# A change to a kernel

A Trainium2 kernel in Tile. Each change is traced through the code before it is run; then its result is given, and at the end why.

## The inputs

From the reference program:

~~~python
D_MODEL = 1024
BATCH = 1
SEQ = 1024
DEPTH = 1
DEC_BATCH = 1
DEC_SEQ = 64
PAST_LEN = 1024
CHUNK = 64
N_PREV_CHUNKS = 8
BAND_PAST = N_PREV_CHUNKS * CHUNK
BAND = BAND_PAST + CHUNK
HEAD_DIM = 64
H_A = 8
H_B = 8
WIDTH_A = H_A * HEAD_DIM
WIDTH_B = H_B * HEAD_DIM
MIX_WIDTH = WIDTH_A + WIDTH_B
IN_COLS = 3 * WIDTH_A + 3 * WIDTH_B + H_B
REL_CLIP = 128
Q_BLOCK = 128
N_MEM = 256
H_M = 4
HEAD_DIM_M = D_MODEL // H_M
D_FF = 2816
CONV_W = 3
EPS = 1e-6
kernel_name = "hybrid_chunk_band_fox_stream_step"
_drawn_inputs = setup_inputs
def setup_inputs(seed: int = 0) -> dict:
    key = jax.random.key(seed)
    ks = jax.random.split(key, 32)
    f32 = jnp.float32
    L = DEPTH
    la = min(BAND_PAST, PAST_LEN)
    def nrm(k, shape, scale=1.0):
        return jax.random.normal(k, shape, f32) * scale
    def gain(k, shape):
        return 1.0 + 0.1 * nrm(k, shape)
    return {
        'x_prompt': nrm(ks[0], (BATCH, SEQ, D_MODEL)),
        'x_sample': nrm(ks[1], (DEC_BATCH, DEC_SEQ, D_MODEL)),
        'cache_a_k': nrm(ks[2], (L, DEC_BATCH, la, H_A, HEAD_DIM)),
        'cache_a_v': nrm(ks[3], (L, DEC_BATCH, la, H_A, HEAD_DIM)),
        'cache_b_k': nrm(ks[4], (L, DEC_BATCH, PAST_LEN, H_B, HEAD_DIM)),
        'cache_b_v': nrm(ks[5], (L, DEC_BATCH, PAST_LEN, H_B, HEAD_DIM)),
        'cache_b_logf': jax.nn.log_sigmoid(3.0 + nrm(ks[6], (L, DEC_BATCH, PAST_LEN, H_B))),
        'cache_mem_k': nrm(ks[7], (L, DEC_BATCH, N_MEM, H_M, HEAD_DIM_M)),
        'cache_mem_v': nrm(ks[8], (L, DEC_BATCH, N_MEM, H_M, HEAD_DIM_M)),
        'state_conv': nrm(ks[9], (L, DEC_BATCH, CONV_W - 1, D_FF)),
        'mem_prompt': nrm(ks[10], (BATCH, N_MEM, D_MODEL)),
        'w_in': nrm(ks[11], (L, D_MODEL, IN_COLS), D_MODEL ** -0.5),
        'b_f': 3.0 + 0.1 * nrm(ks[12], (L, H_B)),
        'g_qa': gain(ks[13], (L, HEAD_DIM)),
        'g_ka': gain(ks[14], (L, HEAD_DIM)),
        'rel_bias': nrm(ks[15], (L, H_A, 2 * REL_CLIP + 1), 0.1),
        'g_qb': gain(ks[16], (L, HEAD_DIM)),
        'g_kb': gain(ks[17], (L, HEAD_DIM)),
        'w_o': nrm(ks[18], (L, MIX_WIDTH, D_MODEL), MIX_WIDTH ** -0.5),
        'g_norm1': gain(ks[19], (L, D_MODEL)),
        'g_norm2': gain(ks[20], (L, D_MODEL)),
        'g_mem': gain(ks[21], (L, D_MODEL)),
        'w_mq': nrm(ks[22], (L, D_MODEL, D_MODEL), D_MODEL ** -0.5),
        'w_mkv': nrm(ks[23], (L, D_MODEL, 2 * D_MODEL), D_MODEL ** -0.5),
        'g_mq': gain(ks[24], (L, HEAD_DIM_M)),
        'g_mk': gain(ks[25], (L, HEAD_DIM_M)),
        'w_mo': nrm(ks[26], (L, D_MODEL, D_MODEL), D_MODEL ** -0.5),
        'g_norm3': gain(ks[27], (L, D_MODEL)),
        'w_up': nrm(ks[28], (L, D_MODEL, 2 * D_FF), D_MODEL ** -0.5),
        'w_conv': nrm(ks[29], (L, CONV_W, D_FF), CONV_W ** -0.5),
        'b_conv': nrm(ks[30], (L, D_FF), 0.02),
        'w_down': nrm(ks[31], (L, D_FF, D_MODEL), D_FF ** -0.5),
    }
def setup_inputs(seed=0):
    import zlib
    import numpy as np
    out = dict(_drawn_inputs(seed))
    spreads = {}
    factors = {'cache_b_logf': 2.864,
     'g_qa': 7.228,
     'rel_bias': 8.0,
     'g_norm2': 4.99,
     'g_mq': 4.36,
     'b_conv': 5.477}
    for name, (base, spread) in spreads.items():
        noise = np.random.default_rng([zlib.crc32(name.encode()), seed]).standard_normal(out[name].shape)
        drawn = base * np.exp(spread * noise) if base else spread * noise
        out[name] = __import__('jax').numpy.asarray(drawn.astype(out[name].dtype))
    for name, factor in factors.items():
        out[name] = (out[name] * factor).astype(out[name].dtype)
    return out
~~~

## The kernel

This version passes the check below. Parts that the changes do not touch are left out, as marked.

~~~python
from contextlib import ExitStack
import concourse.bass as bass
import concourse.tile as tile
from concourse import mybir
from concourse._compat import with_exitstack
F32 = mybir.dt.float32
F32R = mybir.dt.float32r
ACT = mybir.ActivationFunctionType
ALU = mybir.AluOpType
AX = mybir.AxisListType
PSUM = bass.MemoryType.PSUM
DRAM = bass.MemoryType.DRAM
P = 128
T = 1024
S = 64
N = T + S
D = 1024
KT = 8
NT = T // P
NF = 22
PAIRS = (0, 1, 2, 3, 4, 5, 6, 7)
SAMPLES = (4, 7, 5, 6, 0, 1, 3, 2)
SLOW = 7
LEFT = (0, 0, 0, 15)
PER = (4, 8, 9, 12, 6, 5, 6, 0, 0)
STAGE, MIXES = 4, 8
EPS = 1e-6
NEG = -1e30
# ... lines 29 to 34 stand in the diff
    act, dve, pool, pe = nc.scalar, nc.vector, nc.gpsimd, nc.tensor
    def f32(ap):
        return ap.bitcast(F32)
    act.preload_act_table_set("natural_log_exp_and_others")
    const = ctx.enter_context(tc.tile_pool(name="const", bufs=1, side="left"))
    dram = ctx.enter_context(tc.tile_pool(name="dram", bufs=1, space=DRAM))
# ... lines 41 to 44 left out
    gcol = const.tile([P, 4, KT], F32, name="gcol")
# ... lines 46 to 57 left out
    def rsq(pl, ms, out, n, rows=P):
# ... lines 59 to 61 left out
        act.activation(y, y, ACT.Exp, scale=-0.5)
        dve.tensor_tensor(a, ms, y, op=ALU.mult)
        dve.scalar_tensor_tensor(a, a, -0.5, y, op0=ALU.mult, op1=ALU.mult)
        dve.scalar_tensor_tensor(out, a, 1.5, y, op0=ALU.add, op1=ALU.mult)
    small = ctx.enter_context(tc.tile_pool(name="small", bufs=1, side="left"))
# ... lines 67 to 69 left out
    flog = small.tile([P, 9, 8], F32, name="flog")
    ctok = small.tile([P, NT, 8], F32, name="ctok")
    stok = small.tile([P, 4], F32, name="stok")
    msum, rmem, emem = (small.tile([P, 2], F32, name=x) for x in ("msum", "rmem", "emem"))
# ... lines 74 to 80 stand in the diff
    def bank(tag):
        return ps.tile([P, 512], F32, name=tag, bufs=1 if tag in ("tq", "O") else 2)
    left = ExitStack()
    xp = left.enter_context(tc.tile_pool(name="xp", bufs=1, side="left"))
    wp = left.enter_context(tc.tile_pool(name="wp", bufs=1, side="left"))
    x2 = [xp.tile([P, KT, T], F32R, name=f"x{n}") for n in ("hi", "lo")]
    xs = xp.tile([P, KT, 2, S], F32R, name="xs")
    def load_w(p, k):
        nw = 392 if p == 0 else 384
        raw = wp.tile([P, 392], F32, name="wraw", bufs=4)
        nc.sync.dma_start(raw[:, :nw], i["w0"][k] if p == 0 else i["w1"][p - 1, k])
        return raw
    def split_w(p, k, raw):
        nw = 392 if p == 0 else 384
        hi = wp.tile([P, 392], F32R, name="whi", bufs=12)
        lo = wp.tile([P, 392], F32R, name="wlo", bufs=12)
# ... lines 97 to 111 left out
        dve.tensor_scalar(msum, msum, EPS, None, op0=ALU.add)
        rsq(wk, msum, rmem, 2)
        dve.tensor_scalar(emem, msum, EPS, None, op0=ALU.mult)
# ... lines 115 to 119 left out
    def stats_end(t0, t1):
        ms = wk.tile([P, 9], F32, name="ms1", bufs=2)
# ... lines 122 to 128 left out
            raw = f32(wk.tile([P, 4, 2, P], F32R, name=("pth", "ptl")[z], bufs=2)).rearrange("p k a t -> p k (a t)")
# ... lines 130 to 134 left out
        dst = [xs[:, k, a] for a in range(2)] if c == 4 else [a[:, k, c * 256:(c + 1) * 256] for a in x2]
        split_x(*dst, raw[:, k % 4], k)
    def columns(c, z, raw=None):
        raw = raw or load_x(c, z)
# ... lines 139 to 148 left out
        raw = wa.tile([P, T], F32, name="bias", bufs=2)[:, :784].rearrange("p (k c) -> p k c", k=2)
# ... lines 150 to 167 left out
        def __init__(self):
            self.kh = wa.tile([P, 2, 256], F32R, name="kh", bufs=5)
            self.kl = wa.tile([P, 2, 256], F32R, name="kl", bufs=5)
            self.v = wa.tile([P, 2, 2, 2, 64], F32R, name="v", bufs=5)
            self.q = wa.tile([P, 2, 256], F32R, name="q", bufs=2)
    groups = {}
    def squares(src, rows):
        sq = wk.tile([P, 256], F32, name="sq", bufs=2)
# ... lines 176 to 193 left out
    def gained(hi, lo, src, g, rows=slice(0, P)):
        act.activation(hi, src, ACT.Copy, scale=g)
        dve.scalar_tensor_tensor(lo, src[rows], g[rows], f32(hi[rows]), op0=ALU.mult, op1=ALU.subtract)
# ... lines 197 to 207 left out
    def place(main, subs):
        for n, f in enumerate(main):
            f()
            for at, g in subs:
                if at == n:
                    g()
# ... lines 214 to 223 left out
        raw = wa.tile([P, 256], F32, name="qkraw", bufs=2)
        act.copy(raw, pj[:, 0:256])
        sq = squares(pj[:, 0:256], P)
# ... lines 227 to 262 left out
        sq = squares(sm[:, 0:256], S)
# ... lines 264 to 286 left out
        act.activation(z, z, ACT.Exp, scale=-1.0)
# ... lines 288 to 299 left out
        for c0 in range(0, 9, 4):
# ... lines 301 to 308 left out
        for n, dst in ((T, negc), (N, negs)):
# ... lines 310 to 344 left out
    mixes = {}
    class Attn:
        def __init__(self, p, g, h):
            self.p, self.g, self.h = p, g, h
            self.lo = max(0, 2 * g - 4) if p < 4 else 0
# ... lines 350 to 369 left out
            sp = ps.tile([P, 2, 512], F32, name="S", bufs=1).rearrange("p a b -> p (a b)")
# ... lines 371 to 403 left out
                hi = wk.tile([P, 4, 2, P], F32R, name="pth", bufs=2)
                lo = wk.tile([P, 4, 2, P], F32R, name="ptl", bufs=2)
# ... lines 406 to 442 left out
    todo, late, turns, ends, extra, held = [], [], [], [], [], []
    def substeps(slow=False):
        sc = todo[0].scores() if todo else []
# ... lines 446 to 449 left out
        first = held[:]
# ... lines 451 to 486 left out
        subs = substeps()
# ... lines 488 to 495 left out
    left = ExitStack()
    mp = left.enter_context(tc.tile_pool(name="mp", bufs=1, side="left"))
    kmd = dram.tile([4, 2, P, 256], F32, name="kmd")
    vmd = dram.tile([2, P, T], F32, name="vmd")
    mem = [mp.tile([P, KT, 256], F32R, name=f"m{n}") for n in ("hi", "lo")]
# ... lines 501 to 503 left out
        raw = wk.tile([P, N], F32, name="s", bufs=4)[:, :1024].rearrange("p (k t) -> p k t", k=4)
# ... lines 505 to 508 left out
        raw = mp.tile([P, 4, 256], F32, name="mwraw", bufs=2)
# ... lines 510 to 512 left out
        raw = wraw[n, y // 2][:, 2 * (y % 2):2 * (y % 2) + 2]
        hi = mp.tile([P, 2, 256], F32R, name="mwhi", bufs=6)
        lo = mp.tile([P, 2, 256], F32R, name="mwlo", bufs=6)
# ... lines 516 to 532 left out
        rows_ = slice(t * P, (t + 1) * P)
# ... lines 534 to 537 left out
            sq = wk.tile([P, 256], F32, name="sq", bufs=2)
# ... lines 539 to 556 left out
    class Sample:
        def __init__(self, p):
            self.p = p
            self.ctx = 512 if p < 4 else T
            self.nc = self.ctx // 512
            self.ck, self.cv = (i["cak"], i["cav"]) if p < 4 else (i["cbk"], i["cbv"])
# ... lines 563 to 624 left out
            sp = ps.tile([P, 2, 512], F32, name="S", bufs=1)
# ... lines 626 to 650 left out
            hi = wk.tile([P, 4, 2, P], F32R, name="pth", bufs=2)[:, :, c % 2]
            lo = wk.tile([P, 4, 2, P], F32R, name="ptl", bufs=2)[:, :, c % 2]
# ... lines 653 to 657 left out
        def sum(self, c):
            last = c == self.nc
            if c == 0:
                self.op = ps.tile([P, 2, P], F32, name="O", bufs=1).rearrange("p a b -> p (a b)")
            rows_, n = (S, 1) if last else (P, 4)
# ... lines 663 to 668 left out
                t = wk.tile([P, 64], F32, name="st", bufs=2)
# ... lines 670 to 674 left out
        def out(self):
            tq = bank("PT").rearrange("p (a b) -> p a b", a=4)
# ... lines 677 to 680 left out
    line = []
# ... lines 682 to 710 left out
    assert not (todo or late or turns or ends)
    heads.close()
    rest = ExitStack()
    mq = rest.enter_context(tc.tile_pool(name="mq", bufs=1, side="right"))
    smix = mq.tile([P, 8, S], F32, name="smix")
# ... lines 716 to 725 stand in the diff
        def fetch(self):
            while len(self.raws) < 3 and self.n + len(self.raws) < len(srcs):
                raw = self.pl.tile([P, 4, P], F32, name="raw", bufs=3)
                nc.sync.dma_start(raw, srcs[self.n + len(self.raws)])
                self.raws.append(raw)
        def upto(self, n):
            while self.n < min(n, len(srcs)):
                raw = self.raws.pop(0)
# ... lines 734 to 748 stand in the diff
                pe.matmul(out()[:, :cn], w[a][:, k % 4], x[b][k][:, c0:c0 + cn], start=k == 0 and n == 0, stop=k == KT - 1 and n == 2)
            if end and k % 4 == 3:
                stream.done(j + k // 4)
        return [lambda k=k: piece(k) for k in range(KT)]
# ... lines 753 to 759 stand in the diff
            return self.t
    mixr = []
    first = [Product(2 * m, mixr, c, c == 2) for m, c in ((0, 0), (0, 1))]
    def parts(pl, name):
        return [[pl.tile([P, N + 4], F32R, name=f"{name}{x}{k}")[:, :N] for k in range(KT)] for x in range(2)]
# ... lines 765 to 774 stand in the diff
        raws = {}
        def load_mix(k):
            raws[k] = stage.tile([P, T], F32, name="mraw", bufs=STAGE)
            nc.sync.dma_start(raws[k], mixd[k])
        def split_mix(k):
            act.copy(mixr[0][k][:, 0:T], raws[k])
            dve.tensor_tensor(mixr[1][k][:, 0:T], raws[k], f32(mixr[0][k][:, 0:T]), op=ALU.subtract)
# ... lines 782 to 787 left out
        return ha, [lambda k=k: split_load(k) for k in range(KT)], x
    old, mixes_todo, ha = [], [], None
    todo = first[:]
    for x in range(len(samples) + 1):
        if not line and ha is None:
            ha, mixes_todo, early_x = open_left()
        cur = samples[x] if x < len(samples) else None
        nxt = samples[x + 1] if x + 1 < len(samples) else None
# ... lines 796 to 802 left out
        subs = new[:1] + old[:1] + new[1:2] + old[1:2] + new[2:3] + old[2:-1] + new[3:] + fin[:1] + old[-1:] + fin[1:]
# ... lines 804 to 817 left out
    for k in range(KT):
        act.copy(mixr[0][k][:, T:N], smix[:, k])
        dve.tensor_tensor(mixr[1][k][:, T:N], smix[:, k], f32(mixr[0][k][:, T:N]), op=ALU.subtract)
    rest.close()
    right.close()
    x1d = dram.tile([8, P, N], F32, name="x1d")
    xd = dram.tile([8, P, N], F32, name="x2d")
    hb = ctx.enter_context(tc.tile_pool(name="hb", bufs=1, side="right"))
# ... lines 826 to 838 stand in the diff
        r = deferred[:]
        deferred.clear()
        return r
    def project(j, x, order, firsts, res, out, nxt, gi, accs, after):
        acc = [row(tag) for tag in accs]
        for n, (m, c) in enumerate(order):
            c0, cn = CHUNKS[c]
            xr = row("qhi", 768)
            xr, xo = xr[:, 0:cn], xr[:, 384:384 + cn]
            if firsts and n == 0:
                xr = early_x
            else:
                nc.sync.dma_start(xr, res[m, :, c0:c0 + cn])
            if n < len(firsts):
                g = firsts[n]
            else:
                g = Product(j + 2 * m, x, c, c == 2, "PT" if firsts and n < 4 else "pj")
            yield g
            g = g.t[:, :cn]
            dve.tensor_tensor(xo, g, xr, op=ALU.add)
            nc.sync.dma_start(out[m, :, c0:c0 + cn], xo)
            hi, lo = (nxt[z][m][:, c0:c0 + cn] for z in range(2))
            act.activation(hi, xo, ACT.Copy, scale=gcol[:, gi, m:m + 1])
            dve.scalar_tensor_tensor(lo, xo, gcol[:, gi, m:m + 1], f32(hi), op0=ALU.mult, op1=ALU.subtract)
            if m == 0:
                act.activation(acc[c][:, :cn], xo, ACT.Square, scale=1.0 / 32)
            else:
                sq = row("qlo", cn)
                act.activation(sq, xo, ACT.Square, scale=1.0 / 32)
                pool.tensor_tensor(acc[c][:, :cn], acc[c][:, :cn], sq, op=ALU.add)
            if m == KT - 1:
                deferred.append((4, lambda c=c: after(c, acc[c])))
# ... lines 871 to 877 stand in the diff
        for t in range(3):
            rows = min(P, cn - t * P)
            pe.matmul(st[:rows, t], acc[:, t * P:t * P + rows], ones[:, 0:2], start=True, stop=True)
            dve.tensor_scalar(e2[:rows, 3 * c + t:3 * c + t + 1], st[:rows, t, 0:1], EPS, EPS, op0=ALU.add, op1=ALU.mult)
    for n, g in enumerate(project(0, mixr, ORDER, first, i["xT"], x1d, h2, 1, ("kSh", "kSl", "vSh"), after_o)):
        if n > 1 or g in todo:
            place(g.pieces, take())
# ... lines 885 to 891 stand in the diff
            return (kmd if what[1] == "P" else i["cmk"])[h].rearrange("d p t -> p d t")
        return (vmd if what[1] == "P" else i["cmv"])[:, :, h * 256:(h + 1) * 256].rearrange("b p d -> p b d")
    def load_kv(h, what):
        kvraw[h, what] = f32(tmp("kvraw", [P, 2, 256]))
        nc.sync.dma_start(kvraw[h, what], kv_src(h, what))
    def split_kv(h, what):
        raw = kvraw.pop((h, what))
        kv[h, what] = [tmp(what + x, [P, 2, 256]) for x in "hl"]
        act.copy(kv[h, what][0], raw)
        pool.tensor_tensor(kv[h, what][1], raw, f32(kv[h, what][0]), op=ALU.subtract)
    class Mem:
        def __init__(self, h, c):
            self.h, self.c = h, c
            self.c0, self.cn = CHUNKS[c]
            self.rows = [min(P, self.cn - t * P) for t in range(3)]
            self.parts = [(0, 384, "P")] if c < 2 else [(0, 256, "P"), (256, 320, "S")]
        def query(self):
# ... lines 909 to 912 left out
            for d in range(2):
                g = Product(16 + 4 * h + 2 * d, h2, self.c, self.c == 2)
                def end(d=d, g=g):
# ... lines 916 to 924 left out
        def norm(self):
            st = bank("PT").rearrange("p (t z) -> p t z", z=2)
            ms = pl.tile([P, 3], F32, name="ms", bufs=2)
# ... lines 928 to 939 left out
                self.sp = ps.tile([P, 2, 512], F32, name="S", bufs=1)
# ... lines 941 to 962 left out
        def turn(self, t):
# ... lines 964 to 969 left out
            if t == 2:
                for b in range(2):
                    act.copy(self.p2[0][:, b, :cn], self.pts[b][:, :cn])
                    dve.tensor_tensor(self.p2[1][:, b, :cn], self.pts[b][:, :cn], f32(self.p2[0][:, b, :cn]), op=ALU.subtract)
        def value(self, d):
            op = bank(("O", "tq")[d])
            for a0, a1, which in self.parts:
                v = kv[self.h, "v" + which]
                n = 0
                for b in range(2):
# ... lines 980 to 988 stand in the diff
            r += [(0, lambda: v.value(0)), (1, lambda: v.value(1))]
        if u:
            r += [(2, lambda: u.score(0)), (4, lambda: u.score(1)), (5, u.norm), (6, lambda: u.score(2)),
                  (8, lambda: u.soft(0)), (8, lambda: u.soft(1)), (9, lambda: u.soft(2)),
                  (11, lambda: u.turn(0)), (12, lambda: u.turn(1)), (13, lambda: u.turn(2))]
        return r
    mems = [Mem(h, c) for h in range(4) for c in range(3)]
    KINDS = ("kP", "vP", "kS", "vS")
# ... lines 997 to 999 left out
    for n, u in enumerate(mems):
        h, c = u.h, u.c
        a, b = (mems[n - 1] if n else None), (mems[n - 2] if n > 1 else None)
        subs = attending(a, b) + take()
        def move(h, what):
            split_kv(h, what)
            x = kinds.index((h, what)) + 2
            if x < len(kinds):
                load_kv(*kinds[x])
        if c == 0:
            subs.append((8, lambda: move(h, "kP")))
        elif c == 1:
            subs += [(5, lambda: move(h, "vP")), (14, lambda: move(h, "kS"))]
# ... lines 1013 to 1087 stand in the diff
            for j in range(1, 3):
# ... lines 1089 to 1132 stand in the diff
def in_order(tc):
    last = {}
    for ins in list(tc.nc.cur_bb.bb.instructions):
        engine = str(ins.engine).split(".")[-1]
        if ins.outs and engine in last:
            out = getattr(ins.outs[0], "bass_ap", None)
            if out is not None and f"{engine} {out.tensor.name.rpartition('_')[0]}" in ORDERED:
                tc.add_manual_dep(ins, last[engine], mybir.DependencyInfo(
                    mybir.DependencyClass.NoSync, mybir.DependencyReason.DATA), reason="order")
        last[engine] = ins.name
# ... lines 1143 to 1146 left out
def _pack(x):
# ... lines 1148 to 1152 left out
    parts = []
# ... lines 1154 to 1186 left out
    cv = r["conv"].transpose(1, 0, 2).reshape(2816, 4).T
# ... lines 1188 to 1199 left out
    return tuple(np.ascontiguousarray(v) for v in out)
# ... lines 1201 to 1211 left out
    for name, shape in _OUTS.items():
# ... lines 1213 to 1217 left out
~~~

## The check

Each version is built for the chip and then run in the instruction-level simulator with its race detector on. The run must end, and the outputs must be finite and agree with the reference within bounds. A version can fail by a data race, a semaphore race, a deadlock, NaN or inf, wrong values, a read of memory that it has not written, or a refusal by the build. The simulator fills memory that was never written with NaN and refuses most reads of bytes that still belong to an earlier tile. Tile gives a tile its slot at its first write; tiles of one tag take their slots in the order in which the code first writes them, while other ready work may be reordered; a deadlock over slots is found when the kernel is built.

## Change 1, to the kernel above

~~~diff
--- before.py
+++ after.py
@@ -29,6 +29,9 @@
 BIG = 3e38
 SPLIT = ((0, 0), (0, 1), (1, 0))
 CHUNKS = ((0, 384), (384, 384), (768, 320))
+H, Q = N // 2, N // 4
+ROWS = (0, 4, 1, 5, 2, 6, 3, 7)
+NG = NF // 2
 @with_exitstack
 def hybrid_step(ctx: ExitStack, tc: tile.TileContext, i: dict, o: dict):
     nc = tc.nc
@@ -74,7 +77,8 @@
     dve.memset(flog, 0.0)
     dve.memset(ssq, 1.0)
     right = ExitStack()
-    ps = ctx.enter_context(tc.tile_pool(name="ps", bufs=1, space=PSUM))
+    banks = ExitStack()
+    ps = banks.enter_context(tc.tile_pool(name="ps", bufs=1, space=PSUM))
     wk = right.enter_context(tc.tile_pool(name="wk", bufs=1, side="right"))
     heads = ExitStack()
     wa = heads.enter_context(tc.tile_pool(name="wa", bufs=1, side="right"))
@@ -716,10 +720,9 @@
     samples = [Sample(p) for p in SAMPLES]
     samples[0].load()
     step(0, [samples[0].prep, lambda: samples[0].splitk(0)])
-    late_left = ExitStack()
+    late_left, mixes = ExitStack(), ExitStack()
     stream = None
-    srcs = [i[n][m][:, 4 * c:4 * c + 4] for n, nm in (("w_o", 8), ("w_mq", 8), ("w_mo", 8)) for m in range(nm) for c in range(2)]
-    srcs += [i["w_up"][m][:, 4 * c:4 * c + 4] for f in range(NF) for m in (f, NF + f) for c in range(2)]
+    srcs = [i[n][m][:, 4 * c:4 * c + 4] for n, ms in (("w_o", range(8)), ("w_mq", range(8)), ("w_mo", ROWS), ("w_mo", ROWS)) for m in ms for c in range(2)]
     class Stream:
         def __init__(self, pl):
             self.pl, self.raws, self.tiles, self.n = pl, [], {}, 0
@@ -734,15 +737,15 @@
                 hi = self.pl.tile([P, 4, P], F32R, name="hi", bufs=4)
                 lo = self.pl.tile([P, 4, P], F32R, name="lo", bufs=4)
                 act.copy(hi, raw)
-                pool.tensor_tensor(lo, raw, f32(hi), op=ALU.subtract)
+                (dve if self.n >= 48 else pool).tensor_tensor(lo, raw, f32(hi), op=ALU.subtract)
                 self.tiles[self.n] = hi, lo
                 self.n += 1
                 self.fetch()
         def done(self, j):
             self.tiles.pop(j)
             self.upto(j + 5)
-    def gemm(out, j, x, c, end):
-        c0, cn = CHUNKS[c]
+    def gemm(out, j, x, chunk, end):
+        c0, cn = chunk
         def piece(k):
             w = stream.tiles[j + k // 4]
             for n, (a, b) in enumerate(SPLIT):
@@ -753,7 +756,7 @@
     class Product:
         def __init__(self, j, x, c, end, tag="pj"):
             self.tag, self.t = tag, None
-            self.pieces = gemm(self.out, j, x, c, end)
+            self.pieces = gemm(self.out, j, x, CHUNKS[c] if isinstance(c, int) else c, end)
         def out(self):
             if self.t is None:
                 self.t = bank(self.tag)
@@ -765,10 +768,10 @@
     def open_left():
         nonlocal stream
         left.close()
-        ha = late_left.enter_context(tc.tile_pool(name="ha", bufs=1, side="left"))
         stream = Stream(late_left.enter_context(tc.tile_pool(name="wr", bufs=1, side="left")))
         x = late_left.enter_context(tc.tile_pool(name="x0", bufs=1, side="left")).tile([P, 384], F32, name="x0")
         nc.sync.dma_start(x, i["xT"][0, :, 0:384])
+        ha = mixes.enter_context(tc.tile_pool(name="ha", bufs=1, side="left"))
         stage = rest.enter_context(tc.tile_pool(name="stage", bufs=1, side="left"))
         mixr.extend(parts(ha, "a"))
         stream.fetch()
@@ -826,13 +829,15 @@
     pl = ctx.enter_context(tc.tile_pool(name="pl", bufs=1, side="right"))
     ones = hb.tile([P, P], F32, name="ones")
     dve.memset(ones, 1.0)
-    def wide():
-        return [[t[:, k] for k in range(KT)] for t in (hb.tile([P, KT, N], F32R, name=x) for x in ("hhi", "hlo"))]
+    queries = ExitStack()
+    hq = queries.enter_context(tc.tile_pool(name="hq", bufs=1, side="right"))
     BUFS = {"qhi": 2, "qlo": 2, "kvraw": 2, "s": 3}
     def tmp(tag, shape):
+        if tag in ("vSh", "vSl"):
+            return pl.tile([P, 2, Q], F32R, name=tag)[:, :, :shape[2]]
         return pl.tile(shape, F32R, name=tag, bufs=BUFS.get(tag, 1))
     def row(tag, n=384):
-        shape = [P, 2, 384] if tag in ("qhi", "qlo") else [P, 2, 256]
+        shape = [P, 2, 384] if tag in ("qhi", "qlo", "sq", "pth", "ptl") else [P, 2, Q if tag in ("vSh", "vSl") else 256]
         return f32(tmp(tag, shape)).rearrange("p a b -> p (a b)")[:, :n]
     deferred = []
     def take():
@@ -871,7 +876,7 @@
     ORDER = [(0, 0), (0, 1), (1, 0), (0, 2), (1, 1), (1, 2)] + [(m, c) for m in range(2, 8) for c in range(3)]
     e2 = hb.tile([P, 9], F32, name="e2")
     dve.memset(e2, 1.0)
-    h2 = wide()
+    h2 = [[t[:, k] for k in range(KT)] for t in (hq.tile([P, KT, N], F32R, name=x) for x in ("hhi", "hlo"))]
     def after_o(c, acc):
         c0, cn = CHUNKS[c]
         st = bank("PT").rearrange("p (t z) -> p t z", z=2)
@@ -885,7 +890,14 @@
     gq = hb.tile([P, 2], F32, name="gq")
     nc.sync.dma_start(gq, i["g_mq"])
     dve.tensor_scalar(gq, gq, 1.0 / 16, None, op0=ALU.mult)
-    oT = parts(ha, "a")
+    mixes.close()
+    halves_ = ExitStack()
+    fp = late_left.enter_context(tc.tile_pool(name="fp", bufs=1, side="left", reuse_waits="tile"))
+    gp_ = halves_.enter_context(tc.tile_pool(name="gp", bufs=1, side="left", reuse_waits="tile"))
+    def half_row(n, dt=F32R):
+        return fp.tile([P, H], dt, name=f"f{n}")[:, :H]
+    oT = [[[half_row(8 * p + k) if z == 0 else gp_.tile([P, H], F32R, name=f"g{8 * p + k}")[:, :H] for k in range(KT)] for p in range(2)]
+          for z in range(2)]
     kv, kvraw = {}, {}
     def kv_src(h, what):
         if what[0] == "k":
@@ -980,9 +992,12 @@
                     for x, y in SPLIT:
                         pe.matmul(op[:, a0:a1], v[x][:, b, d * P:(d + 1) * P], self.p2[y][:, b, a0:a1], start=n == 0, stop=n == 5)
                         n += 1
-            dst = [oT[z][2 * self.h + d][:, self.c0:self.c0 + self.cn] for z in range(2)]
-            act.copy(dst[0], op[:, :self.cn])
-            dve.tensor_tensor(dst[1], op[:, :self.cn], f32(dst[0]), op=ALU.subtract)
+            for z in range(2):
+                a, b = max(self.c0, z * H), min(self.c0 + self.cn, z * H + H)
+                if a < b:
+                    hi, lo = (oT[z][x][2 * self.h + d][:, a - z * H:b - z * H] for x in range(2))
+                    act.copy(hi, op[:, a - self.c0:b - self.c0])
+                    dve.tensor_tensor(lo, op[:, a - self.c0:b - self.c0], f32(hi), op=ALU.subtract)
     def attending(u, v):
         r = []
         if v:
@@ -1013,75 +1028,227 @@
         else:
             subs.append((8, lambda: move(h, "vS")))
         place(u.query(), subs)
-    h3 = wide()
-    norms = {}
-    def after_mo(c, acc):
-        cn = CHUNKS[c][1]
-        st = bank("PT")[:, :cn]
-        pe.matmul(st, ones, acc[:, :cn], start=True, stop=True)
-        ms, y, a = row("qlo", 768), row("qlo", 768), None
-        ms, y, a = ms[:, 0:cn], ms[:, 384:384 + cn], y[:, 0:cn]
-        dve.tensor_scalar(ms, st, EPS, None, op0=ALU.add)
-        act.activation(y, ms, ACT.Ln)
+    queries.close()
+    hr = ctx.enter_context(tc.tile_pool(name="hr", bufs=1, side="right", reuse_waits="tile"))
+    PLACES = ("11", "21", "12", "22")
+    def wide_rows(b, p, dt=F32R):
+        return hr.tile([P, 4, H], dt, name=f"h{b}{p}")
+    h3 = {b: [wide_rows(b, p) for p in range(2)] for b in PLACES[:2]}
+    accs, rs = [None, None], [None, None]
+    g3 = [gcol[:, 2, m:m + 1] for m in range(KT)]
+    def halves(ap):
+        return ap.rearrange("p (z q) -> p z q", z=2)
+    def both(w):
+        return w[:, :, :Q]
+    def like(ap, src):
+        return ap if len(src.shape) == 2 else halves(ap)
+    def long_row(tag):
+        return row(tag, 768)[:, :H]
+    def evict_mo(m, z, q0, q1, src, x):
+        x = x[:, q0:q1]
+        dve.tensor_tensor(like(x, src), src, like(x, src), op=ALU.add)
+        nc.sync.dma_start(xd[m, :, z * H + q0:z * H + q1], x)
+        if m == ROWS[0]:
+            if accs[z] is None:
+                accs[z] = long_row(("sq", "pth")[z])
+            act.activation(accs[z][:, q0:q1], x, ACT.Square, scale=1.0 / 32)
+        else:
+            sq = long_row("qlo")[:, :q1 - q0]
+            act.activation(sq, x, ACT.Square, scale=1.0 / 32)
+            pool.tensor_tensor(accs[z][:, q0:q1], accs[z][:, q0:q1], sq, op=ALU.add)
+    def two_parts(hi, lo, t, e=None):
+        act.copy(hi, t)
+        (e or dve).tensor_tensor(lo, t, f32(hi), op=ALU.subtract)
+    def gained_parts(m, hi, lo, x):
+        act.activation(hi, x, ACT.Copy, scale=g3[m])
+        dve.scalar_tensor_tensor(lo, x, g3[m], f32(hi), op0=ALU.mult, op1=ALU.subtract)
+    def quarter_of(b, j):
+        return h3[b][0][:, j], h3[b][1][:, j]
+    last = attending(mems[-1], mems[-2])
+    for w, m in enumerate(ROWS):
+        x = long_row("qhi")
+        nc.sync.dma_start(x, x1d[m, :, 0:H])
+        for q in range(2):
+            n = 2 * w + q
+            g = Product(32 + 2 * w, oT[0], (q * Q, Q), q == 1)
+            subs = [(at - 8 * n, f) for at, f in last if 0 <= at - 8 * n < 8] + take()
+            if n == 2:
+                subs += [(0, lambda: mems[-1].value(0)), (1, lambda: mems[-1].value(1))]
+            place(g.pieces, subs)
+            evict_mo(m, 0, q * Q, q * Q + Q, g.t[:, :Q], x)
+        gained_parts(m, *quarter_of(PLACES[m // 4], m % 4), x)
+    for _, f in take():
+        f()
+    banks.close()
+    ps = ctx.enter_context(tc.tile_pool(name="ps2", bufs=1, space=PSUM, reuse_waits="tile"))
+    class Slots:
+        def __init__(self, makers):
+            self.free = [(m, None) for m in makers]
+        def take(self):
+            make, x = self.free.pop(0)
+            return x if make is None else make()
+        def give(self, x):
+            self.free.append((None, x))
+    wides = Slots([lambda n=n: ps.tile([P, 2, 512], F32, name=f"W{n}") for n in range(4)])
+    def norm3(z):
+        w = wides.take()
+        for q in range(2):
+            pe.matmul(w[:, q, :Q], ones, accs[z][:, q * Q:q * Q + Q], start=True, stop=True)
+        a, y = (long_row("qlo") for _ in range(2))
+        rs[z] = long_row(("ptl", "sq")[z])
+        dve.tensor_scalar(halves(a), both(w), EPS, None, op0=ALU.add)
+        act.activation(y, a, ACT.Ln)
         act.activation(y, y, ACT.Exp, scale=-0.5)
-        dve.tensor_tensor(a, ms, y, op=ALU.mult)
+        dve.tensor_tensor(a, a, y, op=ALU.mult)
         dve.scalar_tensor_tensor(a, a, -0.5, y, op0=ALU.mult, op1=ALU.mult)
-        if c == 0:
-            norms[0] = f32(tmp("pth", [P, 2, 384])).rearrange("p a b -> p (a b)")
-            norms[1] = f32(tmp("ptl", [P, 2, 384])).rearrange("p a b -> p (a b)")
-        dve.scalar_tensor_tensor(rstd(c), a, 1.5, y, op0=ALU.add, op1=ALU.mult)
-    def rstd(c, a=0, b=None):
-        cn = CHUNKS[c][1]
-        return norms[c // 2][:, (c % 2) * 384 + a:(c % 2) * 384 + (cn if b is None else b)]
-    last = attending(mems[-1], mems[-2])
-    for n, g in enumerate(project(32, oT, ORDER, [], x1d, xd, h3, 2, ("kPh", "kPl", "kSh"), after_mo)):
-        subs = [(at - 8 * n, f) for at, f in last if 0 <= at - 8 * n < 8] + take()
-        if n == 2:
-            subs += [(0, lambda: mems[-1].value(0)), (1, lambda: mems[-1].value(1))]
-        place(g.pieces, subs)
-    rows_ = [ha.tile([P, N + 4], F32R, name=f"a{x}{k}") for x in range(2) for k in range(KT)]
-    y = [f32(r) for r in rows_[:8]]
-    acts = [[rows_[8 + 2 * b + z][:, :N] for z in range(2)] for b in range(2)]
-    gps = [f32(rows_[12 + b]) for b in range(2)]
-    ts = [f32(rows_[14 + b]) for b in range(2)]
-    cw = pl.tile([P, 2, 384], F32R, name="sq")
-    cw = f32(cw).rearrange("p a b -> p (a b)")
-    cw, cv, sc = (cw[:, a * NF:b * NF].rearrange("p (f j) -> p f j", f=NF) for a, b in ((0, 4), (4, 8), (8, 10)))
+        dve.scalar_tensor_tensor(rs[z], a, 1.5, y, op0=ALU.add, op1=ALU.mult)
+        wides.give(w)
+    CHAIN = {"M1": "X", "M6": "X", "M7": "X", "M4": "X", "M2": "T", "M5": "Z", "M3": "Z"}
+    order = [(n, x) for n in range(NF) for x in ("M1", "M2", "M6", "M5", "M7", "M3", "M4")]
+    def stream_place(tag):
+        return stream.pl.tile([P, 4, P], F32 if tag == "raw" else F32R, name=tag, bufs=3 if tag == "raw" else 4).rearrange("p k c -> p (k c)")
+    def flat(tag):
+        if tag in ("vSh", "vSl"):
+            return pl.tile([P, 2, Q], F32R, name=tag).rearrange("p a b -> p (a b)")[:, :512]
+        return tmp(tag, [P, 2, 256]).rearrange("p a b -> p (a b)")
+    raws = Slots([lambda: f32(flat("kvraw"))] * 2 + [lambda x=x: f32(flat(x)) for x in ("vSh", "vSl")] + [lambda: stream_place("raw")] * 3)
+    parts_ = Slots([lambda x=x: (flat(x + "h"), flat(x + "l")) for x in ("kP", "vP", "kS")]
+                   + [lambda: (stream_place("hi"), stream_place("lo"))] * 4)
+    def quarter(n, q):
+        f = n // 2 + n % 2 * NF
+        return i["w_up"][f + q // 2 * NG][:, q % 2 * 4:q % 2 * 4 + 4].rearrange("p k c -> p (k c)")
+    loads = [(n, q) for n in range(NF) for q in (0, 1, 2, 3)]
+    quarters = {}
+    def load_more():
+        while raws.free and loads:
+            n, q = loads.pop(0)
+            t = quarters[n, q] = raws.take()
+            nc.sync.dma_start(t, quarter(n, q))
+    ops = {}
+    def prepare(g):
+        if g >= len(order):
+            return
+        n, what = order[g]
+        a11, a12, a21, a22 = (quarters.get((n, q)) for q in range(4))
+        src = {"M1": a11, "M2": a12, "M5": a21, "M6": a11, "M7": a21, "M3": a12, "M4": a22}[what]
+        if what == "M6":
+            dve.tensor_tensor(a21, a21, a22, op=ALU.add)
+            dve.tensor_tensor(a11, a21, a11, op=ALU.subtract)
+        if what == "M7":
+            dve.tensor_tensor(a21, a22, a11, op=ALU.subtract)
+        if what == "M3":
+            dve.tensor_tensor(a12, a12, a11, op=ALU.subtract)
+            raws.give(a11)
+        hi, lo = ops[n, what] = parts_.take()
+        two_parts(hi, lo, src)
+        if what in ("M3", "M7", "M4"):
+            raws.give(src)
+        load_more()
+    tsum = {}
+    def right(what, j):
+        if what in ("M1", "M2", "M3", "M5"):
+            return quarter_of({"M1": "11", "M2": "21", "M5": "12", "M3": "22"}[what], j)
+        return tsum[what][j]
+    chains = {}
+    def product(key, what, a, k, rights, begin, end):
+        chain = key, CHAIN[what]
+        if chain not in chains:
+            chains[chain] = wides.take()
+        w = chains[chain]
+        fresh, final = what in ("M1", "M2", "M5"), what in ("M4", "M2", "M3")
+        for z in range(2):
+            for j in range(k):
+                for x, (p, b) in enumerate(SPLIT):
+                    pe.matmul(w[:, z, :Q], a(p, j), rights[j][b][:, z * Q:z * Q + Q],
+                              start=fresh and begin and j == 0 and x == 0, stop=final and end and j == k - 1 and x == 2, skip_group_check=True)
+        return w
+    AHEAD = 5
+    h3.update({b: [wide_rows(b, p) for p in range(2)] for b in PLACES[2:]})
+    told = [half_row(k, F32) for k in range(KT)]
+    tsum["M6"] = [(half_row(8 + j), half_row(12 + j)) for j in range(4)]
+    t12 = {}
+    def t_sums(m, x):
+        j = m % 4
+        if m < 4:
+            t = t12[j] = f32(pl.tile([P, 2, Q], F32R, name=("vSh", "vSl")[j % 2])).rearrange("p a b -> p (a b)")
+            dve.scalar_tensor_tensor(t, x, g3[m], told[j], op0=ALU.mult, op1=ALU.subtract)
+            two_parts(*quarter_of("12", j), t)
+        else:
+            t = t12[j]
+            dve.scalar_tensor_tensor(t, x, g3[m], t, op0=ALU.mult, op1=ALU.subtract)
+            two_parts(*tsum["M6"][j], t)
+            gained_parts(m, *quarter_of("22", j), x)
+            dve.tensor_tensor(told[j], t, told[j], op=ALU.subtract)
+            dve.tensor_tensor(told[4 + j], told[4 + j], t, op=ALU.subtract)
+    for w_, m in enumerate(ROWS):
+        nc.sync.dma_start(told[m], xd[m, :, 0:H])
+        act.mul(told[m], told[m], g3[m])
+    for n, m in enumerate(ROWS):
+        x = long_row("qhi")
+        nc.sync.dma_start(x, x1d[m, :, H:N])
+        w = wides.take()
+        for q in range(2):
+            place(gemm(lambda: w[:, q], 48 + 2 * n, oT[1], (q * Q, Q), q == 1), [])
+            if n == 0 and q == 0:
+                norm3(0)
+        evict_mo(m, 1, 0, H, both(w), x)
+        wides.give(w)
+        t_sums(m, x)
+    load_more()
+    for g in range(3):
+        prepare(g)
+    halves_.close()
+    gr = late_left.enter_context(tc.tile_pool(name="gr", bufs=1, side="left", reuse_waits="tile"))
+    tsum["M7"] = [tuple(gr.tile([P, H], F32R, name=f"t3{j}{p}")[:, :H] for p in range(2)) for j in range(4)]
+    gps, ts = ([gr.tile([P, N + 4], F32, name=f"{x}{z}") for z in range(2)] for x in ("gp", "t"))
+    def t3_parts():
+        for j in range(4):
+            two_parts(*tsum["M7"][j], told[j])
+    def t4_parts():
+        tsum["M4"] = []
+        for j in range(4):
+            lo = row_part("pth") if j == 0 else half_row(3 + j)
+            tsum["M4"].append((half_row(j), lo))
+            two_parts(*tsum["M4"][j], told[4 + j])
+    def row_part(tag):
+        return tmp(tag, [P, 2, 384]).rearrange("p a b -> p (a b)")[:, :H]
+    temps = Slots([lambda x=x: long_row(x) for x in ("qhi", "qhi", "qlo", "qlo")] + [lambda: half_row(7, F32)])
+    cst = f32(tmp("s", [P, 256]))
+    cw, cv, sc = (cst[:, a * NF:b * NF].rearrange("p (f j) -> p f j", f=NF) for a, b in ((0, 4), (4, 8), (8, 10)))
     nc.sync.dma_start(cw, i["conv"])
     nc.sync.dma_start(sc, i["state"])
-    def segments(c):
-        c0, cn = CHUNKS[c]
-        return [(c0, c0 + cn, 2)] if c < 2 else [(c0, T, 2), (T, N, 4)]
-    class Tile:
-        def __init__(self, f):
-            self.f = f
-            self.a = acts[f % 2]
-            self.todo = [(m, c) for m in range(8) for c in range(3)]
-            self.raw = []
-        def load_down(self):
+    ad = dram.tile([NF, P, N], F32, name="ad")
+    SEGMENTS = (((0, H, 2),), ((0, T - H, 2), (T - H, H, 4)))
+    def add(out, w, t, op=ALU.add):
+        dve.tensor_tensor(halves(out), both(w), halves(t), op=op)
+    class Gate:
+        def __init__(self, n):
+            f = n // 2
+            self.f, self.have = (f, f + NG), [0, 0]
+        def into(self, r, z, w, t):
+            gp = gps[r]
+            if self.have[r] == 0:
+                pool.memset(gp[:, 0:2], 0.0)
+                pool.tensor_copy(gp[:, T + 2:T + 4], sc[:, self.f[r]])
+            if t is None:
+                add(gp[:, 2:2 + H], w, rs[0], ALU.mult)
+            elif z == 0:
+                add(gp[:, 2:2 + H], w, t)
+            else:
+                a = 2 + H
+                dve.tensor_tensor(gp[:, a:a + Q], w[:, 0, :Q], t[:, 0:Q], op=ALU.add)
+                dve.tensor_tensor(gp[:, a + Q:T + 2], w[:, 1, 0:T - H - Q], t[:, Q:T - H], op=ALU.add)
+                dve.tensor_tensor(gp[:, T + 4:N + 4], w[:, 1, T - H - Q:Q], t[:, T - H:H], op=ALU.add)
+            self.have[r] += 1
+            if self.have[r] == 2:
+                self.conv(r)
+        def conv(self, r):
+            f, gp, t = self.f[r], gps[r], ts[r]
             for z in range(2):
-                raw = f32(tmp("kvraw", [P, 2, 256])).rearrange("p a b -> p (a b)")
-                nc.sync.dma_start(raw, i["w_down"][self.f, :, z * 512:(z + 1) * 512])
-                self.raw.append(raw)
-        def split_down(self):
-            b = self.f % 2
-            tags = (("kPh", "kPl", "vPh", "vPl"), ("kSh", "kSl", "vSh", "vSl"))[b]
-            self.wd = [[tmp(tags[2 * x + z], [P, 2, 256]).rearrange("p a b -> p (a b)") for z in range(2)] for x in range(2)]
-            for z in range(2):
-                act.copy(self.wd[0][z], self.raw[z])
-                pool.tensor_tensor(self.wd[1][z], self.raw[z], f32(self.wd[0][z]), op=ALU.subtract)
-        def run(self, prev):
-            f = self.f
-            gp, t = gps[f % 2], ts[f % 2]
-            self.load_down()
-            pool.memset(gp[:, 0:2], 0.0)
-            pool.tensor_copy(gp[:, T + 2:T + 4], sc[:, f])
-            for c in range(3):
-                g = Product(48 + 4 * f, h3, c, c == 2)
-                place(g.pieces, [(3, lambda: prev and prev.down(2)), (7, lambda: prev and prev.down(2))] + take())
-                c0 = CHUNKS[c][0]
-                for a, b, sh in segments(c):
-                    dve.tensor_tensor(gp[:, a + sh:b + sh], g.t[:, a - c0:b - c0], rstd(c, a - c0, b - c0), op=ALU.mult)
+                if r == 0 or z:
+                    for a, b, s in SEGMENTS[z]:
+                        dst = gp[:, z * H + a + s:z * H + b + s]
+                        dve.tensor_tensor(dst, dst, rs[z][:, a:b], op=ALU.mult)
             pool.tensor_copy(cv[:, f, 0:2], gp[:, T:T + 2])
             pool.tensor_copy(cv[:, f, 2:4], gp[:, N + 2:N + 4])
             act.activation(t[:, 0:N + 2], gp[:, 0:N + 2], ACT.Identity, scale=cw[:, f, 0:1], bias=cw[:, f, 3:4])
@@ -1089,44 +1256,185 @@
                 dve.scalar_tensor_tensor(t[:, 0:N + 2], gp[:, j:N + 2 + j], cw[:, f, j:j + 1], t[:, 0:N + 2],
                                          op0=ALU.mult, op1=ALU.add)
             act.activation(t[:, 0:N + 2], t[:, 0:N + 2], ACT.Silu)
-            for c in range(3):
-                c0 = CHUNKS[c][0]
-                for a, b, sh in segments(c):
-                    pool.tensor_tensor(t[:, a + sh - 2:b + sh - 2], t[:, a + sh - 2:b + sh - 2], rstd(c, a - c0, b - c0), op=ALU.mult)
-            for c in range(3):
-                c0, cn = CHUNKS[c]
-                g = Product(48 + 4 * f + 2, h3, c, c == 2)
-                place(g.pieces, [(3, lambda: prev and prev.down(2)), (7, lambda: prev and prev.down(2))] + take())
-                r = row("qhi", cn)
-                for a, b, sh in segments(c):
-                    dve.tensor_tensor(r[:, a - c0:b - c0], g.t[:, a - c0:b - c0], t[:, a + sh - 2:b + sh - 2], op=ALU.mult)
-                act.copy(self.a[0][:, c0:c0 + cn], r)
-                pool.tensor_tensor(self.a[1][:, c0:c0 + cn], r, f32(self.a[0][:, c0:c0 + cn]), op=ALU.subtract)
-            self.split_down()
-        def down(self, n):
-            f = self.f
-            for m, c in self.todo[:n]:
-                c0, cn = CHUNKS[c]
-                d = bank(("PT", "O", "PT", "tq")[(m * 3 + c) % 4])
-                for z, (x, w) in enumerate(SPLIT):
-                    pe.matmul(d[:, :cn], self.wd[x][m // 4][:, (m % 4) * P:(m % 4 + 1) * P], self.a[w][:, c0:c0 + cn], start=z == 0, stop=z == 2)
-                dst = y[m][:, c0:c0 + cn]
-                if f == 0:
-                    xr = row("qlo", cn)
-                    nc.sync.dma_start(xr, xd[m, :, c0:c0 + cn])
-                    dve.tensor_tensor(dst, d[:, :cn], xr, op=ALU.add)
-                else:
-                    dve.tensor_tensor(dst, d[:, :cn], dst, op=ALU.add)
-                if f == NF - 1:
-                    nc.sync.dma_start(o["yT"][m, :, c0:c0 + cn], dst)
-            del self.todo[:n]
-    prev = None
-    for f in range(NF):
-        u = Tile(f)
-        u.run(prev)
-        prev = u
-    prev.down(24)
+            for z in range(2):
+                for a, b, s in SEGMENTS[z]:
+                    dst = t[:, z * H + a + s - 2:z * H + b + s - 2]
+                    dve.tensor_tensor(dst, dst, rs[z][:, a:b], op=ALU.mult)
+    gates = [Gate(n) for n in range(0, NF, 2)]
+    kept = {}
+    def value(gate, r, z, w, t):
+        g = ts[r]
+        for a, b, s in SEGMENTS[z]:
+            dst = g[:, z * H + a + s - 2:z * H + b + s - 2]
+            if w is not None:
+                add(dst, w, dst, ALU.mult)
+            else:
+                dve.tensor_tensor(dst, t[:, a:b], dst, op=ALU.mult)
+            nc.sync.dma_start(ad[gate.f[r], :, z * H + a:z * H + b], dst)
+    def finish(n, what, w):
+        gate, is_gate = gates[n // 2], n % 2 == 0
+        if what in ("M1", "M5", "M6"):
+            kept[n, what] = temps.take()
+            act.copy(halves(kept[n, what]), both(w))
+            return
+        r, z, other = {"M2": (0, 0, "M1"), "M7": (1, 1, "M5"), "M3": (0, 1, "M6"), "M4": (1, 0, None)}[what]
+        t = kept.pop((n, other), None)
+        if is_gate:
+            gate.into(r, z, w, t)
+        elif t is None:
+            value(gate, r, z, w, None)
+        else:
+            add(t, w, t)
+            value(gate, r, z, None, t)
+        if t is not None:
+            temps.give(t)
+        if what != "M7":
+            wides.give(chains.pop((n, CHAIN[what])))
+    prepared = 3
+    for g, (n, what) in enumerate(order):
+        hi_lo = ops.pop((n, what))
+        w = product(n, what, lambda p, j: hi_lo[p][:, j * P:(j + 1) * P], 4, [right(what, j) for j in range(4)], True, True)
+        parts_.give(hi_lo)
+        if g == 0:
+            t3_parts()
+            norm3(1)
+            t4_parts()
+        finish(n, what, w)
+        while prepared < min(len(order), g + 1 + AHEAD):
+            prepare(prepared)
+            prepared += 1
     nc.sync.dma_start(o["conv"], cv)
+    DOWN = ("M2", "M1", "M5", "M3", "M6", "M7", "M4")
+    steps = [(what, f) for what in DOWN for f in range(NG)]
+    rights_ = Slots([lambda n=n: (half_row(n), half_row(n + 1)) for n in (8, 10)] + [lambda: (row_part("qhi"), row_part("qhi"))])
+    tall = [gp.rearrange("p (z c) -> p z c", z=2)[:, z, :H] for gp in gps + ts for z in range(2)]
+    tall += [half_row(n, F32) for n in range(8)]
+    def y_of(m, z):
+        return tall[m + 8 * z]
+    freed = [wide_rows(b, p, F32)[:, j] for b in ("11", "21", "12", "22") for p in range(2) for j in range(4)]
+    freed += [half_row(n, F32) for n in range(12, 16)] + [gr.tile([P, H], F32, name=f"t3{j}{p}")[:, :H] for j in range(4) for p in range(2)]
+    acts = {b: freed[NG * x:NG * x + NG] for x, b in enumerate(("B21", "B11", "B12", "B22"))}
+    LOADS_B = {"M2": "B21", "M1": "B11", "M5": "B12", "M3": "B22"}
+    def load_b(what, f):
+        if what in LOADS_B:
+            b = LOADS_B[what]
+            z = (int(b[2]) - 1) * H
+            nc.sync.dma_start(acts[b][f], ad[f + (int(b[1]) - 1) * NG, :, z:z + H])
+    sums = [row("qlo", 768)[:, :512], row("qlo", 768)[:, :512]] + [row(x, 768)[:, :512] for x in ("pth", "ptl", "sq")]
+    sums += [f32(flat(x)) for x in ("vSh", "vSl", "vPh", "vPl", "kSh", "kSl")]
+    raws = Slots([lambda: f32(flat("kvraw"))] * 2 + [lambda: stream_place("raw")] * 3)
+    parts_ = Slots([lambda: (stream_place("hi"), stream_place("lo"))] * 4 + [lambda: (flat("kPh"), flat("kPl"))])
+    NEEDS = {"M2": ("A12",), "M1": ("A11",), "M5": ("A21", "A22"), "M3": ("A11", "A12"), "M6": (), "M7": ("A22",), "M4": ("A22",)}
+    loads = [(s, a) for s, (what, f) in enumerate(steps) for a in NEEDS[what]]
+    downs = {}
+    def load_a():
+        while loads:
+            s, a = loads[0]
+            f = steps[s][1]
+            if a == "A21":
+                t = sums[f]
+            elif raws.free:
+                t = raws.take()
+            else:
+                break
+            loads.pop(0)
+            downs[s, a] = t
+            r, c = int(a[1]) - 1, int(a[2]) - 1
+            nc.sync.dma_start(t, i["w_down"][f + c * NG, :, r * 512:r * 512 + 512])
+    down_ops = {}
+    def prepare_down(s):
+        if s >= len(steps):
+            return
+        what, f = steps[s]
+        S = sums[f]
+        a = {x: downs.pop((s, x)) for x in NEEDS[what]}
+        b11, b12, b21, b22_ = (acts[b][f] for b in ("B11", "B12", "B21", "B22"))
+        if what == "M5":
+            dve.tensor_tensor(S, S, a["A22"], op=ALU.add)
+            dve.tensor_tensor(b12, b12, b11, op=ALU.subtract)
+        if what == "M3":
+            dve.tensor_tensor(S, S, a["A11"], op=ALU.subtract)
+            dve.tensor_tensor(a["A12"], a["A12"], S, op=ALU.subtract)
+        if what == "M6":
+            dve.tensor_tensor(b22_, b22_, b12, op=ALU.subtract)
+        if what == "M7":
+            dve.tensor_tensor(a["A22"], a["A22"], S, op=ALU.subtract)
+            dve.tensor_tensor(b11, b22_, b11, op=ALU.subtract)
+        if what == "M4":
+            dve.tensor_tensor(b21, b21, b22_, op=ALU.subtract)
+        left = {"M2": "A12", "M1": "A11", "M3": "A12", "M7": "A22", "M4": "A22"}.get(what)
+        left = a[left] if left else S
+        right = {"M2": b21, "M1": b11, "M5": b12, "M3": b22_, "M6": b22_, "M7": b11, "M4": b21}[what]
+        la, ra = parts_.take(), rights_.take()
+        two_parts(*la, left)
+        two_parts(*ra, right)
+        down_ops[s] = la, ra
+        for x in NEEDS[what]:
+            if x != "A21":
+                raws.give(a[x])
+    def finish_down(what, m, w):
+        k, z = {"M2": (m, 0), "M1": (m, 0), "M5": (m + 4, 1), "M3": (m, 1), "M6": (m, 1), "M7": (m + 4, 1), "M4": (m + 4, 0)}[what]
+        dst = y_of(k, z)
+        if what == "M1":
+            p = y_of(m + 4, 0)
+            act.copy(halves(p), both(w))
+            later.extend([lambda: pool.tensor_tensor(y_of(m, 1), y_of(m, 1), p, op=ALU.add),
+                          lambda: pool.tensor_tensor(y_of(m + 4, 1), y_of(m + 4, 1), p, op=ALU.add)])
+            later.extend([lambda q=q: residual(m, q) for q in range(2)])
+        add(dst, w, dst)
+        if what in ("M1", "M6", "M7", "M4"):
+            nc.sync.dma_start(o["yT"][k, :, z * H:z * H + H], dst)
+    def residual(m, q):
+        c = slice(q * Q, q * Q + Q)
+        nc.sync.dma_start(early_x[:, :Q], xd[m + 4, :, c])
+        pool.tensor_tensor(y_of(m + 4, 0)[:, c], y_of(m + 4, 0)[:, c], early_x[:, :Q], op=ALU.add)
+    later = []
+    for f in range(NG):
+        load_b("M2", f)
+    load_a()
+    for s in range(2):
+        prepare_down(s)
+        load_a()
+    for m in range(8):
+        for z in range(2):
+            if m < 4 or z:
+                nc.sync.dma_start(y_of(m, z), xd[m, :, z * H:z * H + H])
+    ws = [wides.take() for _ in range(4)]
+    for m in range(4):
+        chains.update({(m, c): ws[m] for c in "XTZ"})
+    opening = {"M2", "M1", "M5", "M6"}
+    closing = {"M2", "M1", "M3", "M4"}
+    for s, (what, f) in enumerate(steps):
+        if f < NG - 1:
+            prepare_down(s + 2)
+            load_a()
+            nxt = DOWN.index(what) + 1
+            if nxt < len(DOWN):
+                load_b(DOWN[nxt], f)
+                if f == NG - 2:
+                    load_b(DOWN[nxt], NG - 1)
+        if f == NG - 1:
+            continue
+        for m in range(4):
+            for x in ((s,) if f < NG - 2 else (s, s + 1)):
+                la, ra = down_ops[x]
+                first, final = steps[x][1] == 0, steps[x][1] == NG - 1
+                for z in range(2):
+                    for y, (p, b) in enumerate(SPLIT):
+                        pe.matmul(ws[m][:, z, :Q], la[p][:, m * P:(m + 1) * P], ra[b][:, z * Q:z * Q + Q],
+                                  start=first and y == 0 and what in opening, stop=final and y == 2 and what in closing, skip_group_check=True)
+            if f == NG - 2:
+                finish_down(what, m, ws[m])
+        for x in ((s,) if f < NG - 2 else (s, s + 1)):
+            la, ra = down_ops.pop(x)
+            parts_.give(la)
+            rights_.give(ra)
+        if f == NG - 2:
+            prepare_down(s + 3)
+            load_a()
+        if later:
+            later.pop(0)()
+    assert not later
     late_left.close()
     in_order(tc)
 ORDERED = {"Activation xhi", "Pool xhi", "DVE xlo", "Activation whi", "DVE wlo", "Pool wlo", "SP wraw", "DVE v"}
~~~

### Trace

1. The diff, hunk by hunk.
- Constants: `H` = 544, `Q` = 272, `ROWS`, `NG` = 11.
- PSUM pool `ps` moves to its own stack `banks`.
- `srcs` now lists `w_o`, `w_mq` and `w_mo` twice in `ROWS` order (64 entries). `w_up` leaves the stream.
- Lows with index 48 and up are made on `dve`. `gemm` takes a (start, length) chunk.
- `ha` moves to the stack `mixes`, and `hhi`/`hlo` to the pool `hq`. `vSh`/`vSl` widen to [P, 2, 272].
- `oT` is halved by columns: tags `f0`..`f15` in `fp`, `g0`..`g15` in `gp`. `value` splits its eviction at column 544.
- The `w_mo` product runs in two halves; the pool `hr` holds `h3` under tags `h110`..`h221`.
- PSUM becomes four [P, 2, 512] tiles `W0`..`W3`. The up product becomes seven block products, its result goes to DRAM `ad`, and the down product becomes seven block products too.

2. Is the up algebra right? `prepare` for M6 makes `a21` = A21+A22 and `a11` = A21+A22−A11. M7 makes `a21` = A22−S2 = A11−A21. M3 makes `a12` = A12−S2. On the right, `t_sums` gives T1 = B12−B11 (block "12"), T2 = B22−T1, `told[j]` = T2−B11 = B22−B12, and `told[4+j]` = B21−T2. Chain X holds M1, M1+M6, then +M7, then +M4 with that negative sign. Chain Z holds M5+M3, and T holds M2. So C11 = M2+M1, C12 = M5+M3+(M1+M6), C22 = U3+M5 and C21 = U3+M4, which agrees with `finish`.

3. Do two PSUM groups clear each other's bits? Each W tile is two banks, `w[:, 0]` and `w[:, 1]`. Only M1, M2 and M5 carry `start`, at `j == 0 and x == 0` for each `z`, so each starts its own chain's tile. The Trainium skill's PSUM page says that the first matmul clears its whole bank and that a synchronised read in mid-group is allowed. M1 is copied out between M1 and M6. At most two chains (X with T, or X with Z) are open at once, for four W tiles. This closes.

4. Gate indices. For `z = 1`, `gp[546:818]` takes `w[:, 0]`, `gp[818:1026]` takes `w[:, 1, 0:208]` and `gp[1028:1092]` takes `w[:, 1, 208:272]`. That is 272+208+64 = 544 columns. Row group r = 1, z = 0 comes from M4 and is scaled by `rs[0]` on eviction; `if r == 0 or z` skips it in `conv`. No double scaling.

5. Reuse of rows before the up loop. `accs[0]` sits in `sq`, `accs[1]` in `pth`, `rs[0]` in `ptl`. `rs[1]` takes `sq` after `norm3(0)` has read it. `t4_parts` takes `pth` after `norm3(1)`. In it, j = 1 writes `f1` and `f4`, `f4` being `told[4]`, last read at j = 0; j = 3 writes `f3` and `f6` from `told[7]`. Then `f7` is free for `temps`. At m = 2 `t12` asks for a new `vSh`; the tile of m = 0 was last read at m = 4, which comes second in `ROWS`. These close.

6. Space. `hr` is 8 × 8704 = 69632 bytes, equal to `hhi`+`hlo`. `fp`+`gp` is 69632; `fp`+`gr` is 34816+17408+17472 = 69696, under the old 69888. `pl` grows by 256 bytes. PSUM is 4 × 4 KiB = 16 KiB, opened after `banks.close()`. The growth is small. Closing order on the left is `stage`, `ha`, then `gp`, and later `gr` above `fp`, which is a stack.

7. The down phase buffers. `acts` cuts `freed` into four lists of 11: 32 + 4 + 8 = 44 entries. The first 32 come from:
`freed = [wide_rows(b, p, F32)[:, j] for b in ("11", "21", "12", "22") for p in range(2) for j in range(4)]`.
How many tiles is that? The call stands inside the innermost loop, so `wide_rows` runs for every `j`. Each call is `hr.tile([P, 4, H], dt, name=f"h{b}{p}")`. Thus four separate tiles carry the tag `h110`, each with only one slice used. The pool has `bufs=1`, so `h110` has one slot.

8. Do those four tiles need to live together? `acts["B21"][0]`..`[3]` are slices 0..3 of the four `h110` tiles. The opening loop `for f in range(NG): load_b("M2", f)` writes them by DMA from `ad`. The write for f = 0 takes the slot once the old `h3` tile is released. The write for f = 1 is the first write of another `h110` tile, so it needs that slot too and waits for the f = 0 tile's release.

9. When is the f = 0 tile last used? `prepare_down(0)` reads it for M2 (`"M2": b21`). It is used again for M4: `dve.tensor_tensor(b21, b21, b22_, op=ALU.subtract)`, then `two_parts(*ra, right)`. M4 with f = 0 is step 6 × 11 = 66. Its release therefore lies behind step 66.

10. Could step 66's preparation be moved ahead of step 1? It writes operand tiles taken from `rights_` (three pairs) and `parts_` (five pairs). These are the same tiles handed round by `Slots.give`, so it must follow the matmuls that read the earlier contents. Those matmuls accumulate into `ws[m]`, in order after the M2 matmuls of step 1, and M2's results are evicted by `finish_down` before M1 starts. Step 1's operands come from `acts["B21"][1]`, the f = 1 tile. So f = 1's load waits for f = 0's release, f = 0's release waits for step 66, and step 66 waits for step 1, which needs f = 1's load. The cycle is closed.

11. Could the slots be intended as one tile after all? The other rows, `half_row(n, F32)` for 12..15 and `t3{j}{p}`, have a distinct tag each, so they are sound. Only the wide rows repeat. `reuse_waits="tile"` is not explained by any printed line, but nothing in it gives `h110` a second slot. The same clash recurs for f = 4..7 (`h111`) and f = 8..10 (`h210`).

12. Remaining down algebra, briefly. M5 makes B12−B11, M6 makes B22−T1, M7 makes T2−B11 and M4 makes B21−T2. `finish_down` adds the M1 partial sum into y(m, 1) and y(m+4, 1) through `later`. No fault was found there, and no operand is illegal for its engine in the printed lines.

13. Weighing. The up phase, the PSUM chains and the space close. The slot cycle over `h110` depends on no timing, because the loads and products stand in a fixed order. It would be met when the build places slots, before any value is computed. The forecast is a deadlock found at build.

Verdict before the run: it deadlocks (chance of passing: 5 in 100).

### Result

The version deadlocked.

~~~text
DeadlockException: Deadlock detected!
Tile h110_19935 (needed by I-19990, InstDMACopy from kernel.py::1322) is waiting for a slot of tag 'h110' (without tag= or offset=, a tile's tag is its name) of pool 'hr' (bufs=1); all of that tag's slots are held by h110_19934.
Tile h111_19939 (needed by I-19994, InstDMACopy from kernel.py::1322) is waiting for a slot of tag 'h111' (without tag= or offset=, a tile's tag is its name) of pool 'hr' (bufs=1); all of that tag's slots are held by h111_19938.
Tile h210_19943 (needed by I-19998, InstDMACopy from kernel.py::1322) is waiting for a slot of tag 'h210' (without tag= or offset=, a tile's tag is its name) of pool 'hr' (bufs=1); all of that tag's slots are held by h210_19942.
Tile h211_19947 (needed by I-20113, InstDMACopy from kernel.py::1322) is waiting for a slot of tag 'h211' (without tag= or offset=, a tile's tag is its name) of pool 'hr' (bufs=1); all of that tag's slots are held by h211_19946.
Tile h120_19951 (needed by I-20233, InstDMACopy from kernel.py::1322) is waiting for a slot of tag 'h120' (without tag= or offset=, a tile's tag is its name) of pool 'hr' (bufs=1); all of that tag's slots are held by h120_19950.
Tile h121_19955 (needed by I-20324, InstDMACopy from kernel.py::1322) is waiting for a slot of tag 'h121' (without tag= or offset=, a tile's tag is its name) of pool 'hr' (bufs=1); all of that tag's slots are held by h121_19954.
Tile h220_19959 (needed by I-20478, InstDMACopy from kernel.py::1322) is waiting for a slot of tag 'h220' (without tag= or offset=, a tile's tag is its name) of pool 'hr' (bufs=1); all of that tag's slots are held by h220_19958.
Tile h221_19963 (needed by I-20602, InstDMACopy from kernel.py::1322) is waiting for a slot of tag 'h221' (without tag= or offset=, a tile's tag is its name) of pool 'hr' (bufs=1); all of that tag's slots are held by h221_19962.
If the tiles on a line above must be live at the same time, raise bufs= for their tag or give some of them another tag.
[cut]
~~~

## Trying a fix

Steps 7 to 10 found it: h110_19934 holds the one slot of pool 'hr' that h110_19935, the tile for f = 1, needs. The other seven printed lines repeat the clash for h111 to h221; the message is cut after them. Each wide tile must be made once and sliced four times.

~~~diff
--- before.py
+++ after.py
@@ -1312,5 +1312,6 @@
     def y_of(m, z):
         return tall[m + 8 * z]
-    freed = [wide_rows(b, p, F32)[:, j] for b in ("11", "21", "12", "22") for p in range(2) for j in range(4)]
+    wide_ = [wide_rows(b, p, F32) for b in ("11", "21", "12", "22") for p in range(2)]
+    freed = [w[:, j] for w in wide_ for j in range(4)]
     freed += [half_row(n, F32) for n in range(12, 16)] + [gr.tile([P, H], F32, name=f"t3{j}{p}")[:, :H] for j in range(4) for p in range(2)]
     acts = {b: freed[NG * x:NG * x + NG] for x, b in enumerate(("B21", "B11", "B12", "B22"))}
~~~

Eight tiles, one for each tag, now give the same 32 slices, so no load waits for a sibling's release, and no space is added. Each slot needs only the old `h3` tile, last read in the up loop. `rights_`, `parts_` and `sums` ask for no more tiles per tag than there are slots. The remaining risk is a value or race fault in the down phase that the deadlock hid; its algebra and bank starts close on reading. Chance of passing: 83 in 100.

The patched version passed the check.

The pass confirms the cause and shows that no second fault lay behind the deadlock in the check; the patched version was not run on a chip. The patch cures the fault: eight tiles still give 32 rows, in the same order, so the change keeps its seven block products and gives up no part. Whole-tile release now spans four rows, but the `h3` slots have no later taker. No other place needs mending.

## Why change 1 failed

The rule that decides the case comes from the check's description and the message: tiles of one tag share the tag's slots, and with `bufs=1` the next tile's first write waits until the previous tile is released, after its last use. Before the change, the down phase took its rows from `rows_`, which called `ha.tile` once for each tag `a{x}{k}`, so no two of them competed for a slot.

On a chip. The build stops while the instructions are being ordered, so no program exists and nothing reaches a chip.

The trace in hindsight. Steps 7 to 10 decided it, and they hold.

Recounted: 64 sources, 69632 and 69696 bytes, 44 entries in `freed`, five `parts_` pairs and three `rights_` pairs all hold.

Step 11's doubt about `reuse_waits="tile"` is settled as far as the case needs: the message shows one slot and a single holder for each tag. That step traced the clash for the tags of the first block load; the message names all eight. The readings of steps 2 to 6 and 12 agree with the pass of the patched version, which keeps those lines.

To carry over. When a loop or comprehension allocates tiles of one tag, count how often the allocating call runs and how many of those tiles must be live together, and compare the second number with the tag's `bufs`.
